# Two-layer transformer step: attention, recurrent unit and two feed-forward blocks

A Trainium2 kernel in Tile, and a series of changes to it. Each change is traced through the code, then its result is given.

The kernel keeps the residual stream feature-major in `self.x` and runs attention, a feed-forward block, a gated linear recurrence and a second feed-forward block, most weights and activations being split into a float32r high part and a low part. `ffn` streams gate and up weights through `ws`, and between units it runs modulation work with `fill` and weight preparation with `keep`, which share the "mraw" tag. The second feed-forward block is `opening` followed by `ffn_halves`: from unit `PLAIN` on it forms gate and up products of both token halves from seven block products, accumulated in PSUM banks by `pair_a`, `pair_b` and `pair_c`. `project_part` and `project_last` add the down products to `self.x`, and `project_last` normalises it and writes y. Data dependencies and slot waits are generated from the tiles' accesses; `issue_after` and `in_order` add ordering edges between instructions of one engine.

## The inputs

The reference program's inputs, by name, type and shape:

~~~text
x_prompt: float32 [1, 128, 1024]
x_sample: float32 [1, 512, 1024]
c: float32 [1, 1024]
cache_k: float32 [1, 1, 256, 16, 64]
cache_v: float32 [1, 1, 256, 16, 64]
state_h: float32 [1, 1, 2, 1024]
c_ctx: float32 [1024]
norm_g: float32 [2, 2, 1024]
w_mod: float32 [2, 1024, 6144]
b_mod: float32 [2, 6144]
attn_w_qkv: float32 [1, 1024, 3072]
attn_w_o: float32 [1, 1024, 1024]
attn_rpb: float32 [1, 16, 15, 31]
lru_w_in: float32 [1, 1024, 2048]
lru_conv_w: float32 [1, 4, 1024]
lru_conv_b: float32 [1, 1024]
lru_w_a: float32 [1, 2, 8, 128, 128]
lru_b_a: float32 [1, 2, 1024]
lru_w_i: float32 [1, 2, 8, 128, 128]
lru_b_i: float32 [1, 2, 1024]
lru_lam: float32 [1, 2, 1024]
lru_w_out: float32 [1, 1024, 1024]
ffn_w_gu: float32 [2, 1024, 5632]
ffn_w_down: float32 [2, 2816, 1024]
final_g: float32 [1024]
~~~

## The kernel

This version passes the check below. Parts that the changes do not touch are left out, as marked.

~~~python
from contextlib import ExitStack, contextmanager, nullcontext
import numpy as np
import concourse.bass as bass
import concourse.tile as tile
from concourse import mybir
from concourse.masks import make_identity
F32 = mybir.dt.float32
F32R = mybir.dt.float32r
AF = mybir.ActivationFunctionType
ALU = mybir.AluOpType
AX = mybir.AxisListType
P = 128
D = 1024
KT = D // P
NLAT = 512
NTOK = 640
NT = NTOK // P
CH = ((0, 320), (320, 640))
CHL = ((0, 384), (384, 640))
CHB = ((320, 642), (0, 320))
ROWS = 8
NH = 16
HD = 64
FF = 2816
NF = FF // P
PAST = 256
EPS = 1e-6
NEG = -1e30
VW = 256
LW = 644
LH = LW // 2
NLT = 7
ORDERED = (mybir.EngineType.PE, mybir.EngineType.DVE, mybir.EngineType.Activation)
C0 = 516
FG = (1, 1, 1)
KEEP = ((0, 0, 0, 0, 2, 2, 2, 2), (2, 1, 1, 1, 1, 1, 0), (2, 1, 1, 1, 1, 1, 1))
DOWN = ((1,) * KT, (0, 0, 0, 1, 1, 0, 0, 0))
MODS = ((0, 2), (0, 4), (0, 3), (0, 5), (1, 1), (1, 0), (1, 4), (1, 3), (1, 2), (1, 5))
NB = 2
KH = KT // 2
HT = NTOK // 2
HB = KH * HT
DEH = 5
PLAIN = 2
CHN = (3, 3, 4, 4, 4, 4)
START = (
    "f x0288 x1288 x2288 x3288 x4288 x5288 x6288 x7288 q0 q1 a1 p010 q2 a2 q3 q4 a3 q5 q6 a4 q7 a5 a6 a7 m v p011 x6128 j n "
    "e01 s01 p000 d0 A0 d1 x6128 t0 t1 w0 r0 A1 p001 x6256 x6256 r1 e00 w1 s00 B0 u0 g00 g11 x6128 p110 g01 g10 h01 l01 h00 "
    "B1 h11 h10 p111 u1 z000 p100 z001 l11 p101 z100 l00 l10 e10 s10 z010 B3 z011 z110 A2 g20 A3 g21 z101 B2 p210 h20 g30 "
    "p200 h21 p211 h30 g31 p201 h31 z201 e20 l21 s20 l20 p310 l31 z111 l30 A4 z200 B4 B5 g40 h40 p311 p300 A5 g41 g50 h41 "
    "l41 g51 z210 h50 p301 h51 z211 z300 l40 e30 s30 z310 w2 l51 l50 z401 u2 z500 z411 w3 z400 A7 g71 B6 z510 z301 B7 A6 "
    "h71 z501 g60 z311 l71 g61 z410 z511 g70 h60 h61 l61 z600 h70 l60 z601 z700 l70 z701 y ")
TAIL = (
    "p0 T r0 p1 m r1 q0 q1 t1 p2 d r2 q2 t2 p3 x r3 s0 s1 q3 t3 p4 F0 r4 F2 s2 q4 t4 p5 r5 F4 s3 q5 t5 p6 r6 s4 F6 q6 s5 s6 p7 r7 q7 s7 y67 ")
COLS = ["ng00", "ng01", "ng10", "ng11", "cw0", "cw1", "cw2", "cw3", "cb",
        "ba0", "ba1", "bi0", "bi1", "lam0", "lam1", "h0", "h1", "bsh", "bsc", "fg"] + [f"bm{l}{j}" for l, j in MODS]
CI = {n: i for i, n in enumerate(COLS)}
def _lay(inp):
    g = {k: np.asarray(v) for k, v in inp.items()}
    def colmajor(v):
        return v.reshape(KT, P).T
    ng, cw = g["norm_g"], g["lru_conv_w"][0]
    vecs = [ng[0, 0], ng[0, 1], ng[1, 0], ng[1, 1], cw[0], cw[1], cw[2], cw[3], g["lru_conv_b"][0],
# ... lines 64 to 69 left out
    def toeplitz(lo, hi, fill):
        e = np.full((NH, ROWS, 47, ROWS), fill, np.float32)
        for r in range(ROWS):
            e[:, r, lo + 23:hi + 24, :] = rpb[:, 7 - r:15 - r, lo + 15:hi + 16].transpose(0, 2, 1)
        return e
    inner = np.lib.stride_tricks.sliding_window_view(toeplitz(-15, 15, 0.0).reshape(NH, ROWS, 376), 256, axis=2)[:, :, 0:128:8]
    edge = np.stack([inner, inner], axis=1).transpose(0, 3, 2, 1, 4).reshape(NH, 16, ROWS, 2, 32, ROWS).copy()
    for i, c0 in enumerate((0, 48)):
        for cl in range(16):
            st = min(max(c0 + cl - 8, 0), 48)
            for j in range(32):
                if not st <= c0 - 8 + j < st + 16:
                    edge[:, 15 - cl, :, i, j] = NEG
    def tiles(w):
        return w.reshape(-1, P, w.shape[1] // P, P).transpose(2, 1, 0, 3)
    wq, gu, dn, wm = g["attn_w_qkv"][0], g["ffn_w_gu"], g["ffn_w_down"], g["w_mod"]
    arr = {
        "x": np.concatenate([np.roll(g["x_sample"].reshape(ROWS, 64, D).transpose(1, 0, 2), 8, axis=0).reshape(NLAT, D),
                             g["x_prompt"].reshape(P, D)]).T,
        "cc": np.stack([g["c"].reshape(KT, P), g["c_ctx"].reshape(KT, P)]).reshape(2 * KT, P),
        "ck": g["cache_k"].reshape(PAST, D).T,
        "cv": g["cache_v"].reshape(2, P, KT, P).transpose(2, 1, 0, 3),
        "wm0": wm[0, :, :2 * D].reshape(2, 4, P, 2, 4, 256).transpose(3, 4, 0, 2, 1, 5),
        "wm": wm.reshape(2, D, 6, D).transpose(0, 2, 3, 1).reshape(12, KT, P, D)[2:],
        "wqk": tiles(wq[:, :2 * D]),
        "wv": wq[:, 2 * D:].reshape(2, 4, P, 4, VW).transpose(3, 0, 2, 1, 4),
        "wo": tiles(g["attn_w_o"][0]),
        "wi": tiles(g["lru_w_in"][0]),
        "wg": np.stack([g["lru_w_a"][0], g["lru_w_i"][0]]).transpose(2, 3, 0, 1, 4),
        "wlo": tiles(g["lru_w_out"][0]),
        "gu": np.stack([tiles(w) for w in gu]),
        "dn": np.stack([tiles(w) for w in dn]),
        "cols": cols,
        "edge": edge.reshape(NH, P, 2, 256),
        "emid": toeplitz(-8, 7, NEG),
    }
    return {k: np.ascontiguousarray(v) for k, v in arr.items()}
OUTS = {"y": (D, NTOK), "nk": (D, P), "nv": (P, D), "nh": (P, 2 * KT)}
def _outs(r):
    y = r["y"].T
    ys = np.roll(y[:NLAT].reshape(64, ROWS, D), -8, axis=0).transpose(1, 0, 2)
    return (np.ascontiguousarray(y[NLAT:]).reshape(1, P, D), np.ascontiguousarray(ys).reshape(1, NLAT, D),
            np.ascontiguousarray(r["nk"].T).reshape(1, 1, P, NH, HD), r["nv"].reshape(1, 1, P, NH, HD),
            np.ascontiguousarray(r["nh"].reshape(P, 2, KT).transpose(1, 2, 0)).reshape(1, 1, 2, D))
def _pieces(t0, t1):
    return [(s, max(a, t0), min(b, t1)) for s, a, b in ((0, 0, NLAT), (1, NLAT, NTOK)) if max(a, t0) < min(b, t1)]
class _Step:
    def __init__(self, ctx, nc, tc, i, o):
        self.ctx, self.nc, self.tc, self.i, self.o = ctx, nc, tc, i, o
        self.main = ctx.enter_context(tc.tile_pool(name="main", bufs=1))
        self.psum = ctx.enter_context(tc.tile_pool(name="psg", bufs=3, space=bass.MemoryType.PSUM))
        self.n, self.ng, self.nu, self.hold, self.late = 0, 0, 0, None, []
        self.anchor, self.pbufs, self.lastq, self.whole, self.nraw, self.px, self.low = None, {}, {}, False, 2, None, None
    def nm(self, s):
        self.n += 1
        return f"{s}_{self.n}"
    def t(self, shape, dt, tag, bufs=1, pool=None):
        return (pool or self.main).tile(shape, dt, tag=tag, name=self.nm(tag), bufs=bufs)
    def ps(self, tag=None):
        tag = tag if tag in self.ptags else self.ptags[0]
        if self.px and tag in ("sp", "mx"):
            return self.px.tile([P, 512], F32, tag="sp", name=self.nm(tag), bufs=2)
        return self.pp.tile([P, 512], F32, tag=tag, name=self.nm(tag), bufs=self.pbufs[tag])
    def pg(self, mx=True):
        self.ng += 1
        if mx and self.share and "mx" in self.pbufs and self.ng % 5 in (1, 3):
            return self.ps("mx")
        return self.psum.tile([P, 512], F32, tag="mm", name=self.nm("mm"), bufs=3)
    @contextmanager
    def phase(self, name, **tags):
        with self.tc.tile_pool(name="ps" + name, bufs=1, space=bass.MemoryType.PSUM, reuse_waits="tile") as self.pp, \
                self.tc.tile_pool(name=name, bufs=1, reuse_waits="tile") as self.sb:
            self.begin(tags)
            yield self.sb
    def begin(self, tags):
        self.wx, self.quota = [tags.pop(t, 0) for t in ("wx", "quota")]
        self.ptags, self.pbufs, self.share = list(tags), tags, True
    def big(self, dt=F32R, n=NTOK):
        return self.t([P, KT, NTOK + 2], dt, "big", 4)[:, :, 0:n]
    def unit(self, src, slot=None):
        nc = self.nc
        if not isinstance(src, tuple):
            _, a, b = src.shape
            raw = self.t([P, a, b], F32, "raw", 3)
            nc.sync.dma_start(raw, src)
        else:
            a, b = KT, P
        if slot is None:
            self.nu += 1
            slot = "x" if self.wx and self.nu % 2 == 0 else "m"
        if slot == "x":
            hi = self.t([P, a, b], F32R, "whx", self.wx, self.sb)
            lo = self.t([P, a, b], F32R, "wlx", self.wx, self.sb)
        else:
            hi = self.t([P, a, b], F32R, "whi", 3)
            lo = self.t([P, a, b], F32R, "wlo", 3)
        if isinstance(src, tuple):
            d = self.kept[src].rearrange("p (h k m) -> p h k m", h=2, k=KT)
            for h, w in enumerate((hi, lo)):
                nc.sync.dma_start(w.bitcast(F32), d[:, h])
        else:
            self.split(hi, lo, raw)
        return hi, lo
    def keep(self, todo, n):
        nc = self.nc
        for _ in range(min(n, len(todo))):
            name, f = key = todo.pop(0)
            raw = self.t([P, D], F32, "mraw", 3, self.sb)
            if name == "wg":
                nc.gpsimd.dma_start(raw.rearrange("p (f m) -> p f m", f=2), self.i[name][2 * f:2 * f + 2].rearrange("f p w d m -> p f (w d m)"))
            else:
                nc.gpsimd.dma_start(raw.rearrange("p (k m) -> p k m", k=KT), self.i[name][1, f] if name == "gu" else self.i[name][f])
            self.kept[key] = d = self.dram.tile([P, 2 * D], F32, tag=f"k{name}{f}", name=f"k{name}{f}")
            high, low = [self.t([P, D], F32R, n, 1, self.sb) for n in ("kwh", "kwl")]
            with self.tc.issue_after(self.mark[0]), self.tc.issue_after(self.mark[1]):
                nc.scalar.copy(high, raw)
                nc.vector.tensor_tensor(low, raw, high.bitcast(F32), ALU.subtract)
            for h, w in enumerate((high, low)):
                nc.gpsimd.dma_start(d[:, h * D:h * D + D], w.bitcast(F32))
    def two(self, src, x):
        nc = self.nc
        n = src.shape[2]
        raw = self.t([P, 2, n, P], F32, "raw", 3)
        nc.sync.dma_start(raw, src.rearrange("f p k m -> p f k m"))
        hi = self.t([P, 2, n, P], F32R, "whx" if x else "whi", 3, self.sb if x else None)
        lo = self.t([P, 2, n, P], F32R, "wlx" if x else "wlo", 3, self.sb if x else None)
        self.split(hi, lo, raw)
        return [(hi[:, j], lo[:, j]) for j in range(2)]
    def ws(self, w, xhi, xlo, evac, fill=1, ch=CH):
        u = self.unit(w)
        for t0, t1 in ch:
            ps = self.chunk(u, xhi, xlo, t0, t1)
            if t1 > NTOK:
                self.bias = self.t([P, 2], F32, "bias", 8)
                self.nc.scalar.copy(self.bias, ps[:, NTOK - t0:])
                t1 = NTOK
            evac(t0, slice(t0, t1), ps[:, 0:t1 - t0])
        self.fill(fill)
    def chunk(self, u, xhi, xlo, t0, t1, mx=True, ps=None, holds=()):
# ... lines 209 to 214 left out
        for k in range(nk):
            with self.tc.issue_after(holds[k]) if k in holds else nullcontext():
                nc.tensor.matmul(ps, hi[:, k], xhi[:, k, s], start=(k == 0), stop=False)
                nc.tensor.matmul(ps, hi[:, k], xlo[:, k, s], start=False, stop=False)
# ... lines 219 to 243 left out
    def mod_cols(self, l, j, out):
        nc = self.nc
        for f in range(KT):
            w = self.t([P, D], F32, "mraw", self.nraw, self.sb)
            nc.gpsimd.dma_start(w, self.i["wm"][l * 6 + j - 2, f])
            for s in range(2):
                prod = self.t([P, D], F32, "mprod", 1, self.sb)
                with self.tc.issue_after(self.anchor) if self.anchor else nullcontext():
                    nc.vector.scalar_tensor_tensor(prod, w, 1.0, self.csb[:, s], ALU.mult, ALU.mult, accum_out=out[:, s, f:f + 1])
            yield
        nc.vector.tensor_tensor(out, out, self.col(f"bm{l}{j}").unsqueeze(1).broadcast_to([P, 2, KT]), ALU.add)
    def mod_ss(self, l, j0, nsub):
        A = self.t([P, 2, KT], F32, f"A{l}{nsub}", 1)
# ... lines 257 to 259 left out
        B = self.t([P, 2, KT], F32, f"B{l}{nsub}", 1)
        yield from self.mod_cols(l, j0, B)
        self.AB[l, nsub, 1] = B
    def mod_gate(self, l, j):
        G = self.t([P, 2, KT], F32, f"G{l}{j}", 1)
# ... lines 265 to 286 left out
    def col(self, n, f=None):
        c = CI[n] * KT
        return self.cols[:, c:c + KT] if f is None else self.cols[:, c + f:c + f + 1]
# ... lines 290 to 307 left out
        def load(src):
            raws.append(self.t([P] + list(src.shape[1:]), F32, "raw", 3))
            nc.sync.dma_start(raws[-1], src)
# ... lines 311 to 333 left out
        def add(k):
            nc.vector.tensor_tensor(ssq, ssq, sq[k], ALU.add)
# ... lines 336 to 343 left out
        def half():
            z["y"] = self.t([P, 8], F32, "ry", 1)[:, 0:NT]
            nc.scalar.activation(z["y"], z["v"], AF.Sqrt)
# ... lines 347 to 361 left out
        def root(s):
            _, a, b = C[s]
            nc.scalar.copy(rsb[:, a:b], z["sp", s])
# ... lines 365 to 370 left out
        def row(g, j):
            rows[g, j] = idle[:, (2 * (g % 2) + j) * n:(2 * (g % 2) + j) * n + n]
            nc.scalar.copy(rows[g, j], pm[g][:, 0:n])
# ... lines 374 to 397 left out
        def weight(u):
            nc.scalar.copy((us + vs)[u][0], raws[u])
        def rest(u):
            nc.vector.tensor_tensor((us + vs)[u][1], raws[u], (us + vs)[u][0].bitcast(F32), ALU.subtract)
# ... lines 402 to 418 left out
        def fill():
            nc.tensor.matmul(acc[1][1], self.ones, self.ones.unsqueeze(1).broadcast_to([P, 4, P]), start=True, stop=True)
# ... lines 421 to 457 left out
    def diag(self, dg, r, n):
        self.dg = self.nc.vector.tensor_tensor(dg, self.ident.unsqueeze(1).broadcast_to([P, n, P]), r.unsqueeze(2).broadcast_to([P, n, P]), ALU.mult).ins
# ... lines 460 to 463 left out
    def stat_root(self, t0, t1, newton=False):
        bl = [min(b, t1 - P) for b in range(t0, t1, P)]
        return t0, t1, bl, self.root(bl, [(self.ssq, 0)] + [(q, t0) for q in self.lastq.get(t0, ())], newton)
# ... lines 467 to 477 left out
    def stat(self, t0, t1, newton=False):
        return self.stat_spread(self.stat_diag(self.stat_root(t0, t1, newton)))
# ... lines 480 to 487 left out
    def scale(self, k, t0, t1, key, hi, lo):
        A = self.need(self.AB, key + (0,))
# ... lines 490 to 493 left out
    def shift(self, key, hi, lo):
        B = self.need(self.AB, key + (1,)).rearrange("p s k -> p k s")
        self.split(hi[:, :, NTOK:NTOK + 2], lo[:, :, NTOK:NTOK + 2], B)
# ... lines 497 to 509 left out
    def project(self, w, hi, lo, gk, nxt=None, done=None, ahead=False, entry=False):
        G = self.need(self.gcols, gk)
# ... lines 512 to 537 left out
    def project_part(self, w, hi, lo, gk):
        G = self.need(self.gcols, gk)
# ... lines 540 to 543 left out
    def project_last(self, w, hi, lo, gk):
        nc, tc = self.nc, self.tc
        G = self.need(self.gcols, gk)
        us = []
        for f in range(0, KT, 2):
            us += self.two(w[f:f + 2], f % 4)
        (a0, a1), (b0, b1) = CHL
        self.ssq = self.t([P, NTOK], F32, "ssq", 1, self.sb)
        x, q, bank, z = self.x, {}, {}, {}
        def gain(f, t0, t1):
            nc.scalar.activation(x[:, f, t0:t1], x[:, f, t0:t1], AF.Copy, scale=self.col("fg", f))
        for f, u in enumerate(us):
            self.residual(f, a0, a1, self.chunk(u, hi, lo, a0, a1), G, True)
            gain(f, a0, a1)
        def load():
            with tc.issue_after(self.sqr):
                nc.scalar.activation(self.t([P, 1], F32, "dum", 1), self.ones[:, 0:1], AF.Sqrt)
        def product(f):
            bank[f] = self.chunk(us[f], hi, lo, b0, b1)
        def add(f):
            self.residual(f, b0, b1, bank[f], G, False)
        def square(f):
            q[f] = self.ssq[:, b0:b1] if f == 0 else self.t([P, HT], F32, "snap", 3, self.sb)[:, 0:b1 - b0]
            nc.scalar.activation(q[f], x[:, f, b0:b1], AF.Square)
        def total(f):
            nc.gpsimd.tensor_tensor(self.ssq[:, b0:b1], self.ssq[:, b0:b1], q[f], ALU.add)
        def moment():
            z["a"] = self.stat_root(a0, a1)
        def diag():
            z["a"] = self.stat_diag(z["a"])
        def spread():
            self.stat_spread(z["a"])
            z["a"] = self.r[0][:, 0:a1 - a0]
        def final(k0, k1, t0, t1, r):
            v = x[:, k0:k1, t0:t1]
            nc.vector.tensor_tensor(v, v, r.unsqueeze(1).broadcast_to([P, k1 - k0, t1 - t0]), ALU.mult)
            nc.sync.dma_start(self.o["y"][k0 * P:k1 * P, t0:t1].rearrange("(k p) t -> p k t", p=P), v)
        def close(*ks):
            self.lastq[b0] = [q[k] for k in ks]
            s = self.stat_diag(self.stat_root(b0, b1, True))
            ps = self.ps("mx")
            for _ in range(3):
                nc.tensor.matmul(ps[:, 0:b1 - b0], self.ones, self.ssq[:, b0:b1], start=True, stop=True)
            self.spread(s[3], s[2], ps, b0)
            for k in (0, KH):
                final(k, k + KH, b0, b1, ps[:, 0:b1 - b0])
        def scale(f):
            gain(f, b0, b1)
        def finals(k):
            final(k, k + 2, a0, a1, z["a"])
        steps = dict(T=load, p=product, r=add, q=square, t=total, s=scale, m=moment, d=diag, x=spread, F=finals, y=close)
        with self.in_order(ORDERED + (mybir.EngineType.Pool,)):
            for step in TAIL.split():
                steps[step[0]](*map(int, step[1:]))
    def qk(self, p, hi, lo, ap, acc=None):
        nc = self.nc
        Q = self.t([P, NTOK], F32, "r", 1)
        Qr = Q[:, 0:NLAT].rearrange("p (b c r) -> p b c r", b=4, r=ROWS)[:, :, ::-1]
        def cr(v):
            return v.rearrange("p (c r) -> p c r", r=ROWS)
        K = self.t([P, 960], F32, "K", 1, ap)
# ... lines 605 to 628 left out
        else:
            self.ws(self.i["wqk"][p], hi, lo, eq, 0)
            self.ws(self.i["wqk"][KT + p], hi, lo, ek, 0)
        nc.sync.dma_start(K[:, 576:832], self.i["ck"][p * P:p * P + P])
        nc.sync.dma_start(self.o["nk"][p * P:p * P + P], K[:, 832:960])
        return Q, K
    def heads(self, Q, K, ap, late=False):
        nc = self.nc
        QS = self.t([P, 2, NTOK], F32R, "QS", 2, ap)
        KS = self.t([P, 2, 960], F32R, "KS", 2, ap)
        KZ = self.kz
        for S, v, lo in ((QS, Q, QS), (KS, K, KZ)):
            for a in range(2):
                hp = slice(a * HD, a * HD + HD)
                op = slice(HD - a * HD, P - a * HD)
                self.cast = nc.scalar.copy(S[hp, a], v[hp]).ins
                if late and a and S is KS:
                    self.low1 = self.low
                    self.tail = lambda hp=hp: nc.vector.tensor_tensor(KZ[hp, 1], K[hp], KS[hp, 1].bitcast(F32), ALU.subtract).ins
                    continue
                self.low, self.low1 = nc.vector.tensor_tensor(lo[op if S is QS else hp, a], v[hp], S[hp, a].bitcast(F32), ALU.subtract).ins, self.low
        for a in range(2):
            hp = slice(a * HD, a * HD + HD)
            op = slice(HD - a * HD, P - a * HD)
            nc.sync.dma_start(KS[op, a].bitcast(F32), KS[hp, a].bitcast(F32))
        return QS, KS, KZ
    def vq(self, q, hi, lo, V, us=None):
        nc = self.nc
        def ev(tk, ps):
            nc.scalar.copy(V[:, tk, q * VW:q * VW + VW], ps)
        self.ast(self.i["wv"][q], hi, lo, ev, us)
    def keys(self, k, b):
        w = k[:, b * P:b * P + 256]
        return bass.AP(tensor=w.tensor, offset=w.offset, ap=[list(w.ap[0]), [576 - b * P, 2], [1, 256]])
    def softmax(self, p, b, QS, KS, KZ, bts, ap):
# ... lines 664 to 672 left out
        for a in range(2):
# ... lines 674 to 681 left out
            nc.vector.reciprocal(rc, sm)
            if a and p < 7:
                nc.scalar.activation(s, s, AF.Copy, scale=rc)
            else:
# ... lines 686 to 695 left out
        for k in self.late[:2]:
            with self.tc.issue_after(self.anchor), self.tc.issue_after(self.cast):
                self.split(*[t[:, k] for t in self.osp])
        self.late = self.late[2:]
# ... lines 700 to 724 left out
    def attend(self, p, QS, KS, KZ, V, O, ap, mid=None):
        nc = self.nc
        cv = self.t([P, 2, P], F32, "cv", 2, ap)
        nc.sync.dma_start(cv, self.i["cv"][p])
        bts = []
        for a in range(2):
# ... lines 731 to 733 left out
            E = self.i["emid"]
            nc.sync.dma_start(bt[:, 0::2], self.i["edge"][h])
            nc.sync.dma_start(bt[:, 1], bass.AP(tensor=E.tensor, offset=h * 3008, ap=[[8, 16], [376, 8], [1, 256]]))
            bts.append(bt)
        for b0 in (0, 2):
            ppt = self.softmax_prompt(QS, KS, KZ, ap) if b0 and p == 7 else None
            pts = [self.softmax(p, b, QS, KS, KZ, bts, ap) for b in (b0, b0 + 1)]
            if b0 and mid:
                mid()
            if b0 and p < 7:
                with self.tc.issue_after(self.evac) if mid else nullcontext():
                    ppt = self.softmax_prompt(QS, KS, KZ, ap)
            self.heads_out(p, b0, pts, ppt, V, cv, self.ps("op"), O)
    def heads_out(self, p, b0, pts, ppt, V, cv, op, O):
# ... lines 748 to 763 left out
        for out, v, w, start, stop in parts():
            with self.tc.issue_after(first) if first is not None else nullcontext():
                mm = nc.tensor.matmul(out, v, w, start=start, stop=stop)
            first = first if first is not None else mm.ins
# ... lines 768 to 776 left out
    def ffn(self, l, hi, lo, fp, last):
        nc = self.nc
        f0 = 0
        todo = [k for f in range(KT) for k in [("wi", f + KT), ("wi", f)] + [("wg", f // 2)] * (1 - f % 2)] + [("wlo", f) for f in range(KT)]
        todo += [("gu", c * NF + f) for f in range(PLAIN) for c in range(2)] + [("gu", PLAIN)]
        for ci, n in enumerate((8, 7, 7)):
            hhi = self.big()
            hlo = self.big()
            sg = {}
            def eg(j):
                def ev(t0, s, ps):
                    if t0:
                        sg[j] = self.t([P, NTOK], F32, "sg", 2, fp)
                    g = sg[j]
                    self.anchor = nc.vector.tensor_tensor(g[:, s], ps, self.rt[:, s], ALU.mult).ins
                    for c, a, b in _pieces(s.start, s.stop):
                        nc.scalar.activation(g[:, a:b], g[:, a:b], AF.Silu, bias=self.bias[:, c:c + 1])
                return ev
            def eu(j):
                def ev(t0, s, ps):
                    u = self.t([P, 320], F32, "up", 2, fp)
                    nc.vector.tensor_tensor(u, ps, self.rt[:, s], ALU.mult)
                    for c, a, b in _pieces(s.start, s.stop):
                        g = sg[j][:, a:b]
                        nc.vector.scalar_tensor_tensor(g, u[:, a - t0:b - t0], self.bias[:, c:c + 1], g, ALU.add, ALU.mult)
                    self.mark = self.split(hhi[:, j, s], hlo[:, j, s], sg[j][:, s])
                    self.anchor = self.mark[1]
                return ev
            for j in range(n):
                f = f0 + j
                self.ws(self.i["gu"][l, f], hi, lo, eg(j), FG[0] * (f > 0 and j < n - 1), CHB)
                self.ws(self.i["gu"][l, NF + f], hi, lo, eu(j), (FG[1] + FG[0] * (j == n - 1)) * (f > 0), CHB)
                self.keep(todo, KEEP[ci][j])
            w = self.i["dn"][l, :, :, f0:f0 + n]
            if ci == 2:
                last(w, hhi, hlo, (l, 5))
            else:
                def between(f, n=DOWN[ci]):
                    self.fill(FG[2])
                    self.keep(todo, n[f])
                self.project(w, hhi, hlo, (l, 5), done=between)
            f0 += n
    def blocks(self, t, names):
        v = t.rearrange("p k t -> p (k t)")
        v = v[:, v.shape[1] - len(names) * HB:]
        for j, n in enumerate(names):
            self.X[n] = v[:, j * HB:j * HB + HB].rearrange("p (k t) -> p k t", k=KH)
    def opening(self, w, hi, lo, gk, key, xd, l):
        nc = self.nc
        G = self.need(self.gcols, gk)
        A, B = [self.need(self.AB, key + (j,)) for j in range(2)]
        us = [self.unit(w[f], "m" if f < KT - DEH else "x") for f in range(KT - 2)]
        self.load_x(xd)
        banks = [(f, c, (self.ps("mx") if c else self.pg(False))[:, 0:HT]) for f in range(KT - DEH) for c in range(2)]
        self.rt = self.t([P, NTOK], F32, "r", 1)
        self.ssq = self.t([P, NTOK], F32, "ssq", 1, self.sb)
        self.lastq, qs, hid, tmp = {}, {}, {}, {}
        def mm(f, c, ks=range(KT), ps=None):
            ps = self.pg()[:, 0:HT] if ps is None else ps
            self.part(ps, us[f], hi, lo, ks, *CH[c])
            return ps
        def res(f, c, ps):
            t0, t1 = CH[c]
            self.residual(f, t0, t1, ps, G, False)
            qs[f, c] = q = self.ssq[:, t0:t1] if f == 0 else self.t([P, HT], F32, "sq", 2, self.sb)
            nc.scalar.activation(q, self.x[:, f, t0:t1], AF.Square)
            nc.gpsimd.dma_start(xd[f * P:f * P + P, t0:t1], self.x[:, f, t0:t1])
            if f == KT - 1:
                self.lastq[t0] = [q]
        def add(f, c):
            t0, t1 = CH[c]
            if 0 < f < KT - 1:
                nc.vector.tensor_tensor(self.ssq[:, t0:t1], self.ssq[:, t0:t1], qs[f, c], ALU.add)
        def start(s):
            self.stat_spread(s)
            nc.scalar.copy(self.rt[:, s[0]:s[1]], self.r[0][:, 0:s[1] - s[0]])
# ... lines 853 to 877 left out
        def outs(j, c):
            return [t[:, j, c * HT:c * HT + HT] for t in (self.hhi, self.hlo)]
        def up(j, c, ps):
            nc.vector.tensor_tensor(hid[j], ps, hid[j], ALU.mult)
            nc.scalar.copy(outs(j, c)[0], hid[j])
        def rest(j, c):
            nc.vector.tensor_tensor(outs(j, c)[1], hid[j], outs(j, c)[0].bitcast(F32), ALU.subtract)
        def sums(k):
            b11, b12, b21, b22 = [self.x[:, j, a:a + HT] for j in (k, k + KH) for a in (0, HT)]
            t2 = self.t([P, HT], F32, "c22", 2, self.sb)
            tmp[k] = ("T1", b11), ("T2", t2), ("T3", b12), ("T4", b21)
            for n, v in zip(("T1", "T2", "T3", "T4"), ((b11, b12, b11), (t2, b22, b11), (b12, b22, b12), (b21, b21, t2))):
                nc.vector.tensor_tensor(*v, ALU.subtract)
                nc.scalar.copy(self.X[n + "h"][:, k], v[0])
        def lows(k):
            for n, v in tmp[k]:
                nc.vector.tensor_tensor(self.X[n + "l"][:, k], v, self.X[n + "h"][:, k].bitcast(F32), ALU.subtract)
            for j in (k, k + KH):
                nc.sync.dma_start(self.x[:, j], xd[j * P:j * P + P])
        last = KT - 1
        self.blocks(self.t([P, 2 * KH, HT], F32R, "xt", 1, self.sb), ("T4h", "T4l"))
        with self.in_order():
            for ks in (range(KT - 2), (KT - 2,)):
                for f, c, ps in banks:
                    mm(f, c, ks, ps)
            f = KT - DEH
            ps = mm(f, 0, range(last), self.ps("mc")[:, 0:HT])
            for g, c, bank in banks:
                mm(g, c, (last,), bank)
            us += [self.unit(w[g], "m") for g in (KT - 2, last)]
            mm(f, 0, (last,), ps)
            for i, (g, c, bank) in enumerate(banks):
                res(g, c, bank)
                if i:
# ... lines 912 to 921 left out
            mm(f, 1, range(KH, KT), ps)
            st = self.stat_diag(st)
            res(f, 1, ps)
            add(f, 1)
            f += 1
            ps = mm(f, 1, range(KH))
            start(st)
            mm(f, 1, range(KH, KT), ps)
            gain(0, 0)
            gain(1, 0)
            self.hhi, self.hlo = [self.big(n=NTOK + 2) for _ in range(2)]
            for t, n in ((self.hhi, "T2"), (self.hlo, "T3")):
                self.blocks(t, (n + "h", n + "l"))
                h = t.rearrange("p k t -> p (k t)")[:, 2 * (NTOK + 2):2 * (NTOK + 2) + HB]
                self.X["B12h" if n == "T2" else "B12l"] = h.rearrange("p (k t) -> p k t", k=KH)
            self.hhi, self.hlo = [t[:, :, 0:NTOK] for t in (self.hhi, self.hlo)]
            g0 = self.unit(("gu", 0), "m")
            u0 = self.unit(("gu", NF), "x")
            raw = self.t([P, KT, P], F32, "raw", 3)
            nc.sync.dma_start(raw, self.i["gu"][l, PLAIN])
            q = {"g": raw, "u": self.i["gu"][l, NF + PLAIN]}
            for f in range(f, last):
                k = 2 * (f - KT + DEH)
                res(f, 1, ps)
                ps = mm(f + 1, 1)
                gain(k, 0)
                low(k - 2, 0)
                gain(k + 1, 0)
                low(k - 1, 0)
                add(f, 1)
            low(KT - 2, 0)
            low(KT - 1, 0)
            res(last, 1, ps)
            g1, u1 = self.unit(("gu", 1), "m"), self.unit(("gu", NF + 1), "m")
            hi2, lo2 = self.unit(("gu", PLAIN), "x")
            q["W"] = {n: (hi2[:, a:a + KH], lo2[:, a:a + KH]) for n, a in (("A11", 0), ("A12", KH))}
            ps = plain(g0, 0, range(KH))
# ... lines 959 to 982 left out
            rest(1, 0)
            self.pair_a(q, False)
            gain(7, 1)
            low(6, 1)
# ... lines 987 to 1007 left out
    def gate_weights(self, l, f):
        nc = self.nc
        raw = self.t([P, KT, P], F32, "raw", 3)
        nc.sync.dma_start(raw, self.i["gu"][l, f])
        hi = self.t([P, KT, P], F32R, "whi", 3)
        lo = self.t([P, KT, P], F32R, "wlo", 3)
        self.split(hi, lo, raw)
        W = {n: (hi[:, a:a + KH], lo[:, a:a + KH]) for n, a in (("A11", 0), ("A12", KH))}
        return {"W": W, "g": raw, "u": self.i["gu"][l, NF + f]}
    def s_sums(self, q):
        nc, g = self.nc, q["g"]
        q["u"], src = self.t([P, KT, P], F32, "raw", 3), q["u"]
        nc.sync.dma_start(q["u"], src)
        ss = q["S"] = [self.t([P, KT, P], F32, "sum", 2, self.sb) for _ in range(2)]
        s1, s2, s3, s4 = [s[:, a:a + KH] for s in ss for a in (0, KH)]
# ... lines 1023 to 1035 left out
    def sum_weights(self, q, first=False):
        for run, after in zip(self.s_sums(q), (self.pw, self.next)):
            with self.tc.issue_after(after):
                run(False)
        with self.tc.issue_after(self.last) if first else nullcontext():
            for i in range(2):
                self.s_split(q, i)
    def last_weights(self, q):
        hi, lo = [self.t([P, KH, P], F32R, n, 1, self.sb) for n in ("wuh", "wul")]
        self.split(hi, lo, q["u"][:, KH:])
        q["W"]["A22"] = hi, lo
    def product(self, ps, W, X, start):
# ... lines 1048 to 1050 left out
        for k in range(KH):
            nc.tensor.matmul(ps, hi[:, k], xh[:, k], start=start and k == 0, stop=False, skip_group_check=not start)
            nc.tensor.matmul(ps, hi[:, k], xl[:, k], start=False, stop=False, skip_group_check=not start)
            nc.tensor.matmul(ps, lo[:, k], xh[:, k], start=False, stop=(k == KH - 1), skip_group_check=not start)
# ... lines 1055 to 1064 left out
    def hidden(self, j, c, u, g):
        nc = self.nc
        hi, lo = [t[:, j, c * HT:c * HT + HT] for t in (self.hhi, self.hlo)]
        nc.vector.tensor_tensor(g, u, g, ALU.mult)
        self.split(hi, lo, g)
    def pair_a(self, q, whole=True):
        W = q["W"]
        q["b"] = b = self.ps("mx")[:, 0:HT]
        self.product(b, W["A11"], "B11", True)
        s1 = self.snap(b)
        a = self.pg(False)[:, 0:HT]
        self.product(a, W["A12"], "B21", True)
        q["g1"] = self.total(a, s1, "g") if whole else (a, s1)
    def pair_b(self, q, j):
        W, b = q["W"], q["b"]
        self.product(b, W["S2"], "T2", False)
        q["u2"] = self.snap(b)
        q["c"] = c = self.ps("mc")[:, 0:HT]
        self.product(c, W["S1"], "T1", True)
        self.product(b, W["S3"], "T3", False)
        u3 = self.snap(b)
        q["c22"] = self.total(c, u3, "c22")
        q["j"] = j
    def pair_c(self, q):
        W, b = q["W"], q["b"]
        self.product(b, W["A22"], "T4", False)
        self.hidden(q["j"], 0, b, q["g1"])
        self.product(q["c"], W["S4"], "B22", False)
        self.hidden(q["j"], 1, q["c22"], self.total(q["c"], q["u2"], "g"))
    def ffn_halves(self, l, q):
        self.wx, self.share = 0, False
        qs = [None] * PLAIN + [q]
        f0 = 0
        for ci, n in enumerate(CHN):
            for j in range(n):
                f = f0 + j
                if f < PLAIN:
                    continue
                if f == len(qs):
                    qs.append(self.gate_weights(l, f))
                    self.pair_a(qs[f])
                if j and f > PLAIN:
                    self.sum_weights(qs[f])
                    self.pair_c(qs[f - 1])
                    self.last_weights(qs[f])
                if j < n - 1:
                    self.pair_b(qs[f], j)
            w = self.i["dn"][l, :, :, f0:f0 + n]
            f0 += n
            if f0 < NF:
                qs.append(self.gate_weights(l, f0))
            with self.in_order(ORDERED[:1]):
                self.pair_b(qs[f], j)
                if f0 < NF:
                    self.pair_a(qs[f0])
                self.pair_c(qs[f])
            if f0 == NF:
                self.share = True
                self.project_last(w, self.hhi, self.hlo, (l, 5))
            else:
                self.sum_weights(qs[f0], ci == 0)
                self.last_weights(qs[f0])
                self.project_part(w, self.hhi, self.hlo, (l, 5))
    def lru_prep(self, pool):
        nc = self.nc
        c = CI["lam0"] * KT
        lam = self.t([P, 2 * KT], F32, "lam", 1, pool)
        nc.sync.dma_start(lam, self.i["cols"][:, c:c + 2 * KT])
        n = 2 * KT
        def sm(tag):
            return self.t([P, n], F32, tag, 1)
# ... lines 1136 to 1167 left out
    def lru(self, hi, lo, yhi, ylo, lp):
        nc = self.nc
        Z = [{} for _ in range(KT)]
        def tile(shape, tag, bufs):
            return self.t(shape, F32, tag, bufs, lp)
# ... lines 1173 to 1176 left out
        def xa(f, z):
            z["u"] = self.unit(("wi", KT + f), "m") if f else self.u0
            z["gw"] = self.t([P, 2, 4, P], F32R, "gw", 2, lp)
            d = self.kept["wg", f // 2].rearrange("p (h f m) -> p h f m", h=2, f=2)[:, :, f % 2]
            nc.sync.dma_start(z["gw"].rearrange("p h g m -> p h (g m)").bitcast(F32), d)
            z["ps"] = self.chunk(z["u"], hi, lo, *CHB[0], ps=self.ps("mx") if f > 1 else self.pg(False)) if f else self.p0[:, 0:CHB[0][1] - CHB[0][0]]
            z["b"] = bias(z["ps"], CHB[0][0])
        def whole(f, z):
            if f == 0:
                dg = tile([P, NT, P], "gl", 3)
                self.diag(dg, self.rs, NT)
                z["pb"] = self.chunk(z["u"], hi, lo, *CHB[1], False)
                z["pg"] = self.ps("mx")[:, 0:CHB[0][1] - CHB[0][0]]
                self.part(z["pg"], self.v0, hi, lo, range(KH), *CHB[0])
                ps = self.pp.tile([P, 1024], F32, tag="gp", name=self.nm("gp"), bufs=2)
                self.spread(dg, range(0, NTOK, P), ps, 0)
# ... lines 1193 to 1195 left out
        def xb(f, z):
            if f:
                z["pb"] = self.chunk(z["u"], hi, lo, *CHB[1], False)
        def nat(z):
            return z["xr"][:, 2:514].rearrange("p (r c) -> p c r", r=ROWS)
# ... lines 1201 to 1206 left out
        def e1(f, z):
            z["xr"] = tile([P, 648], "xr", 2)
            move(z, z["ps"], CHB[0][0], ((nat(z)[:, 32:56], 320, 512, ROWS), (z["xr"][:, 518:646], 512, 640, 0)))
            z["cbs"] = tile([P, 2], "cbs", 2)
            nc.vector.tensor_scalar(z["cbs"], z["b"], self.scw[:, f:f + 1], self.col("cb", f), ALU.mult, ALU.add)
# ... lines 1212 to 1214 left out
        def e2(f, z):
            move(z, z["pb"], 0, ((nat(z)[:, 56:64], 0, 64, ROWS), (nat(z)[:, 0:32], 64, 320, ROWS)))
# ... lines 1217 to 1232 left out
        def gates(n):
            def run(f, z):
                z[n] = ps = self.pp.tile([P, 1024], F32, tag="gp", name=self.nm("gp"), bufs=2)
# ... lines 1236 to 1255 left out
        def cl(f, z):
            nc.vector.tensor_scalar(z["r"], z["r"], -1.0, None, ALU.max)
# ... lines 1258 to 1269 left out
        def sq(f, z):
            nc.scalar.activation(z["r"], z["r"], AF.Sqrt, scale=0.25)
        def ti(f, z):
            nc.vector.scalar_tensor_tensor(z["i"], z["i"], 1.0, z["xc"][:, None, :].broadcast_to([P, 2, LW]), ALU.add, ALU.mult)
        def s1(f, z):
            nc.vector.scalar_tensor_tensor(z["r"], z["a"], 1.0, z["r"], ALU.add, ALU.mult)
        def mu(f, z):
            nc.vector.tensor_tensor(z["i"], z["i"], z["r"], ALU.mult)
# ... lines 1278 to 1292 left out
        def ga(f, z):
# ... lines 1294 to 1296 left out
            if f:
                z["pg"] = self.chunk(z["v"], hi, lo, *CHB[0], False)
            else:
                z["v"] = self.v0
                self.part(z["pg"], z["v"], hi, lo, range(KH, KT), *CHB[0])
        def gb(f, z):
            z["ph"] = self.chunk(z["v"], hi, lo, *CHB[1], False)
        def bg(f, z):
            z["bg"] = bias(z["pg"], CHB[0][0])
        def ega(f, z):
            nc.vector.tensor_tensor(z["g"][:, 320:640], z["pg"][:, 0:320], self.rt[:, 320:640], ALU.mult)
        def egb(f, z):
            nc.vector.tensor_tensor(z["g"][:, 0:320], z["ph"][:, 0:320], self.rt[:, 0:320], ALU.mult)
# ... lines 1310 to 1312 left out
        def yg(f, z):
            nc.vector.tensor_tensor(z["y"], z["y"], z["g"], ALU.mult)
        def hs(f, z):
            nc.scalar.copy(yhi[:, f], z["y"])
        def ls(f, z):
            nc.vector.tensor_tensor(ylo[:, f], z["y"], yhi[:, f].bitcast(F32), ALU.subtract)
# ... lines 1319 to 1334 left out
    def in_order(self, engines=ORDERED):
        code = self.nc.cur_bb.bb.instructions
        n = len(code)
        yield
        last = {}
        for ins in list(code)[n:]:
            if ins.engine in engines:
                if ins.engine in last:
                    self.tc.add_manual_dep(ins, last[ins.engine], mybir.DependencyInfo(mybir.DependencyClass.NoSync, mybir.DependencyReason.DATA), reason="in_order")
                last[ins.engine] = ins.name
    def new_x(self, st):
        pool = st.enter_context(self.tc.tile_pool(name="x", bufs=1, reuse_waits="tile"))
        self.x = self.t([P, KT, NTOK], F32, "x", 1, pool)
    def load_x(self, src):
        for k in range(0, KT, 2):
            self.nc.sync.dma_start(self.x[:, k:k + 2], src[k * P:k * P + 2 * P].rearrange("(k p) t -> p k t", p=P))
    def run(self):
# ... lines 1352 to 1363 left out
        self.dram = dram = self.ctx.enter_context(tc.tile_pool(name="dram", bufs=1, space=bass.MemoryType.DRAM))
        self.kept = {}
        mpool, xpool = ExitStack(), ExitStack()
        self.mpool = mpool.enter_context(tc.tile_pool(name="mods", bufs=1))
# ... lines 1368 to 1372 left out
        self.px = shared.enter_context(tc.tile_pool(name="psx", bufs=2, space=bass.MemoryType.PSUM))
        with ExitStack() as banks:
            self.pp = banks.enter_context(tc.tile_pool(name="psattn", bufs=1, space=bass.MemoryType.PSUM))
            self.begin(dict(tp=2, sp=2, op=1, quota=24))
            with tc.tile_pool(name="start", bufs=1) as sp:
# ... lines 1378 to 1384 left out
                cd = dram.tile([2 * KT, P], F32, tag="cd", name="cd")
# ... lines 1386 to 1389 left out
            V = self.big(F32, NTOK + 2)
            V = V.rearrange("p k t -> p (k t)")[:, 0:NT * D].rearrange("p (t d) -> p t d", t=NT)
            O = self.big(F32)
            self.sb = ap = banks.enter_context(tc.tile_pool(name="attn", bufs=1, reuse_waits="tile"))
# ... lines 1394 to 1396 left out
            QK = self.heads(*self.qk(0, xhi, xlo, ap, acc), ap)
# ... lines 1398 to 1400 left out
            for p in range(8):
# ... lines 1402 to 1405 left out
                if p < 7:
                    QK = self.heads(*(last[0] if last else self.qk(p + 1, xhi, xlo, ap)), ap, p == 6)
# ... lines 1408 to 1429 left out
        xd = dram.tile([D, NTOK], F32, tag="xd", name="xd")
        with self.phase("ffn0", at=2, rr=1, mx=2, wx=2, quota=56) as fp:
            self.project(i["wo"], ohi, olo, (0, 2), ((0, 1), xhi, xlo), None, True)
            def last(w, hhi, hlo, gk):
                self.nh, self.nl = self.big(n=NTOK + 2), self.big(n=NTOK + 2)
                self.project(w, hhi, hlo, gk, ((1, 0), self.nh, self.nl),
# ... lines 1436 to 1456 left out
def build(nc, tc, i, o):
    with ExitStack() as ctx:
        _Step(ctx, nc, tc, i, o).run()
def kernel(**inputs):
# ... lines 1461 to 1464 left out
    ins = {k: nc.dram_tensor(f"in_{k}", v.shape, F32, kind="ExternalInput").ap() for k, v in arrays.items()}
    outs = {k: nc.dram_tensor(f"out_{k}", s, F32, kind="ExternalOutput").ap() for k, s in OUTS.items()}
# ... lines 1467 to 1471 left out
~~~

## The check

Each version is built for the chip and then run in the instruction-level simulator with its race detector on. The run must end, and the outputs must be finite and agree with the reference within bounds. A version can fail by a data race (a PSUM bank conflict among them), a semaphore race, a deadlock, NaN or inf, wrong values, a read of memory that it has not written, or a refusal by the build. The simulator fills memory that was never written with NaN and refuses most reads of bytes that still belong to an earlier tile. Tile gives a tile its slot at its first write; tiles of one tag take their slots in the order in which the code first writes them, while other ready work may be reordered; a deadlock over slots is found when the kernel is built.

## Change 1, to the kernel above

~~~diff
--- before.py
+++ after.py
@@ -804,8 +804,8 @@
                 return ev
             for j in range(n):
                 f = f0 + j
-                self.ws(self.i["gu"][l, f], hi, lo, eg(j), FG[0] * (f > 0 and j < n - 1), CHB)
-                self.ws(self.i["gu"][l, NF + f], hi, lo, eu(j), (FG[1] + FG[0] * (j == n - 1)) * (f > 0), CHB)
+                self.ws(self.i["gu"][l, f], hi, lo, eg(j), FG[0] * (f > 0), CHB)
+                self.ws(self.i["gu"][l, NF + f], hi, lo, eu(j), FG[1] * (f > 0), CHB)
                 self.keep(todo, KEEP[ci][j])
             w = self.i["dn"][l, :, :, f0:f0 + n]
             if ci == 2:
@@ -1107,17 +1107,13 @@
                     self.sum_weights(qs[f])
                     self.pair_c(qs[f - 1])
                     self.last_weights(qs[f])
-                if j < n - 1:
-                    self.pair_b(qs[f], j)
+                self.pair_b(qs[f], j)
             w = self.i["dn"][l, :, :, f0:f0 + n]
             f0 += n
             if f0 < NF:
                 qs.append(self.gate_weights(l, f0))
-            with self.in_order(ORDERED[:1]):
-                self.pair_b(qs[f], j)
-                if f0 < NF:
-                    self.pair_a(qs[f0])
-                self.pair_c(qs[f])
+                self.pair_a(qs[f0])
+            self.pair_c(qs[f])
             if f0 == NF:
                 self.share = True
                 self.project_last(w, self.hhi, self.hlo, (l, 5))
~~~

The change spreads the last unit's two fills over both ws calls in ffn, and in ffn_halves runs each chunk's last pair_b inside the loop, ahead of gate_weights, without in_order. Two things are to be checked: whether the "mx", "mc" and "mm" banks at the chunk's end can be freed in code order without in_order, and whether mod_cols and keep can still take "mraw" slots in code order.

At a chunk's end the code now runs `self.pair_b(qs[f], j)`, `gate_weights`, `self.pair_a(qs[f0])`, `self.pair_c(qs[f])`. `gate_weights` takes only "raw", "whi" and "wlo"; `pair_a` takes an "mx" and an "mm" bank, `pair_b` an "mc" bank. The loop's interior has these calls in the same order for units f-1 and f, so two `q["b"]` banks live at once in both places. The "mm" bank is consumed by `self.total(a, s1, "g")` in its own call; `q["b"]` and `q["c"]` are last used in `pair_c`, ahead of the next request for "mc" and of the request for "mx" that follows `self.pair_a(qs[f0])`; the kernel above held the same banks at this point. `in_order` added only NoSync edges; accesses to `b` order S2, `snap`, S3 and A22. Each unit still calls `pair_b` once.

A chunk's last unit asks for 1 and 1 fills where it asked for 0 and 2, and `ws` itself, outside `fill`, takes no "mraw" slot. First writes remain those of the fills, then `keep`. A `mod_cols` tile is read by two `scalar_tensor_tensor` before `yield`, a `keep` tile within its own iteration, and every `issue_after` target stands earlier. No slot waits on later code.

Verdict: it passes the check.

Result: the version passed the check.

## Change 2, on top of change 1

~~~diff
--- before.py
+++ after.py
@@ -42,7 +42,9 @@
 HB = KH * HT
 DEH = 5
 PLAIN = 2
-CHN = (3, 3, 4, 4, 4, 4)
+CHN = (4, 4, 4, 4, 4)
+PS = 4
+BLK = ((0, 0), (0, 1), (1, 1), (1, 0))
 START = (
     "f x0288 x1288 x2288 x3288 x4288 x5288 x6288 x7288 q0 q1 a1 p010 q2 a2 q3 q4 a3 q5 q6 a4 q7 a5 a6 a7 m v p011 x6128 j n "
     "e01 s01 p000 d0 A0 d1 x6128 t0 t1 w0 r0 A1 p001 x6256 x6256 r1 e00 w1 s00 B0 u0 g00 g11 x6128 p110 g01 g10 h01 l01 h00 "
@@ -83,6 +85,7 @@
     def tiles(w):
         return w.reshape(-1, P, w.shape[1] // P, P).transpose(2, 1, 0, 3)
     wq, gu, dn, wm = g["attn_w_qkv"][0], g["ffn_w_gu"], g["ffn_w_down"], g["w_mod"]
+    ds = tiles(dn[1])[:, :, PLAIN:NF - PS].reshape(KT // 2, 2, P, len(CHN) - 1, PS // 2, 2, P)
     arr = {
         "x": np.concatenate([np.roll(g["x_sample"].reshape(ROWS, 64, D).transpose(1, 0, 2), 8, axis=0).reshape(NLAT, D),
                              g["x_prompt"].reshape(P, D)]).T,
~~~

The change sets CHN to five chunks of four, adds the constants PS and BLK, and computes a regrouped array ds from the second down matrix in _lay. Two things are to be checked: whether a fourth unit in the first chunk writes only columns of hhi and hlo whose earlier contents are finished with, and whether ffn_halves covers all NF units and reaches project_last, which writes y.

`self.hhi` is flat 8 × 642 = 5136 columns wide. `blocks` takes the last 2 × 1280 of them, from 2576 on, and B12 occupies 1284 to 2564. A fourth unit has j = 3 and writes columns 1926 to 2566, which touch B12 alone. The products of `pair_a`, `pair_b` and `pair_c` name B11, B21, B22 and T1 to T4, never B12, and its reads in `opening` are tracked accesses that come earlier. That place holds. `ds` reshapes 16 units to 4 × 2 × 2, and `arr` does not contain it.

`NF` is 2816 // 128 = 22. The former lengths sum to 22; five fours sum to 20. `f0` becomes 4, 8, 12, 16 and 20. After the fifth chunk `f0 < NF` is still true, so unit 20 gets `gate_weights` and `pair_a`, `f0 == NF` is false, and `project_part` runs. The loop over `CHN` then ends.

Units 20 and 21 never reach `pair_c`, and `project_last` is never called. The store to `self.o["y"]` stands in its `final`. `_outs` cuts the first two results from `r["y"]`, which stays unwritten and full of NaN.

Verdict: it produces NaN or inf.

Result: the version produced NaN or inf.

~~~text
output 0 (1, 128, 1024): relative error nan (under 2e-2 is asked for); farthest at (0, 0, 0): nan for -3.0635080337524414; 131072 of 131072 elements are not finite
output 1 (1, 512, 1024): relative error nan (under 2e-2 is asked for); farthest at (0, 0, 0): nan for 9.481111526489258; 524288 of 524288 elements are not finite
output 2 (1, 1, 128, 16, 64): relative error 6.339e-07 (under 2e-2 is asked for); farthest at (0, 0, 71, 12, 57): -10.005157470703125 for -10.005175590515137
output 3 (1, 1, 128, 16, 64): relative error 6.345e-07 (under 2e-2 is asked for); farthest at (0, 0, 37, 11, 1): 10.504777908325195 for 10.504759788513184
output 4 (1, 1, 2, 1024): relative error 3.203e-06 (under 2e-2 is asked for); farthest at (0, 0, 0, 490): 3.1286544799804688 for 3.128589391708374
~~~

## Change 3, to the kernel above

~~~diff
--- before.py
+++ after.py
@@ -1107,8 +1107,7 @@
                     self.sum_weights(qs[f])
                     self.pair_c(qs[f - 1])
                     self.last_weights(qs[f])
-                if j < n - 1:
-                    self.pair_b(qs[f], j)
+                self.pair_b(qs[f], j)
             w = self.i["dn"][l, :, :, f0:f0 + n]
             f0 += n
             if f0 < NF:
~~~

The change removes the condition j < n - 1 in ffn_halves, so the loop calls pair_b for every unit, and keeps the pair_b call under in_order. Two things are to be checked: whether q["b"] receives the S2 and S3 products exactly once per unit before pair_c adds A22, and whether every "mc" bank and snap tile that pair_b takes can get a slot.

The loop now calls `self.pair_b(qs[f], j)` for the last unit of a chunk too, and the block under `in_order` calls it again with the same f and j. The units hit are f = 2, 5, 9, 13, 17 and 21. `pair_b` adds into `q["b"]` with `start` False. The Trainium skill, in "PSUM — Partial Sum Buffer", states that a matmul without the clearing flag accumulates where the written bit is set. After A11·B11 the first call adds S2·T2 and S3·T3, and the second adds both again. The new `q["u2"]` is taken after two S2·T2 and one S3·T3, and `u3` after two of each.

The second call also takes another "mc" bank and new snap tiles. The first bank is last used by `self.total(c, u3, "c22")` inside the first call, and `q["c"]`, `q["u2"]` and `q["c22"]` are rebound, so no later reader holds a slot.

`pair_c` then adds A22·T4 to `b` and multiplies it into the hidden state. Both token halves of these six units carry a surplus S2·T2 + S3·T3, finite but wrong, and it flows through the down product into y.

Verdict: it gives wrong values.

Result: the version gave wrong values.

~~~text
output 0 (1, 128, 1024): relative error 9.226e-01 (under 2e-2 is asked for); farthest at (0, 4, 511): 61.33833312988281 for -24.487028121948242
output 1 (1, 512, 1024): relative error 5.770e-01 (under 2e-2 is asked for); farthest at (0, 503, 772): -50.35652542114258 for 12.531726837158203
output 2 (1, 1, 128, 16, 64): relative error 6.339e-07 (under 2e-2 is asked for); farthest at (0, 0, 71, 12, 57): -10.005157470703125 for -10.005175590515137
output 3 (1, 1, 128, 16, 64): relative error 6.345e-07 (under 2e-2 is asked for); farthest at (0, 0, 37, 11, 1): 10.504777908325195 for 10.504759788513184
output 4 (1, 1, 2, 1024): relative error 3.203e-06 (under 2e-2 is asked for); farthest at (0, 0, 0, 490): 3.1286544799804688 for 3.128589391708374
~~~

## Change 4, on top of change 1

~~~diff
--- before.py
+++ after.py
@@ -892,8 +892,6 @@
         def lows(k):
             for n, v in tmp[k]:
                 nc.vector.tensor_tensor(self.X[n + "l"][:, k], v, self.X[n + "h"][:, k].bitcast(F32), ALU.subtract)
-            for j in (k, k + KH):
-                nc.sync.dma_start(self.x[:, j], xd[j * P:j * P + P])
         last = KT - 1
         self.blocks(self.t([P, 2 * KH, HT], F32R, "xt", 1, self.sb), ("T4h", "T4l"))
         with self.in_order():
@@ -934,6 +932,7 @@
                 self.blocks(t, (n + "h", n + "l"))
                 h = t.rearrange("p k t -> p (k t)")[:, 2 * (NTOK + 2):2 * (NTOK + 2) + HB]
                 self.X["B12h" if n == "T2" else "B12l"] = h.rearrange("p (k t) -> p k t", k=KH)
+            self.wide = [t.rearrange("p k t -> p (k t)") for t in (self.hhi, self.hlo)]
             self.hhi, self.hlo = [t[:, :, 0:NTOK] for t in (self.hhi, self.hlo)]
             g0 = self.unit(("gu", 0), "m")
             u0 = self.unit(("gu", NF), "x")
~~~

The change drops from lows the loads that copy xd back into self.x, and stores flattened full-width views of hhi and hlo as self.wide. Two things are to be checked: whether self.x holds the residual stream, not the differences that sums writes there, when project_part and project_last add to it, and whether self.wide leaves the slots and later accesses of hhi and hlo as they were.

`sums` names four blocks of `self.x` for k and k + 4: b11, b12, b21 and b22. It writes b12 - b11 over b11, b22 - b12 over b12, and b21 - t2 over b21, as operands T1, T3 and T4. Before that, `res` has called `residual`, squared `self.x` and stored it with `nc.gpsimd.dma_start(xd[f * P:f * P + P, t0:t1], self.x[:, f, t0:t1])`. The deleted loop in `lows` copied those rows back once the low parts had been formed. The printed `self.load_x(xd)` stands ahead of every `res`, so it does not bring these rows back.

`self.x` now enters `ffn_halves` with differences in three of the four blocks of each k. `project_last` calls `self.residual(f, ...)` on it, applies `gain`, and `final` multiplies `x` and stores it to `self.o["y"]`. The down products are thus added to differences instead of the residual stream; the values are finite, and both results cut from y are wrong.

`self.wide` holds views made by `rearrange`. It allocates no tile and issues no instruction, and the next line binds `self.hhi` and `self.hlo` to the same slices, so that place holds.

Verdict: it gives wrong values.

Result: the version gave wrong values.

~~~text
output 0 (1, 128, 1024): relative error 1.225e+00 (under 2e-2 is asked for); farthest at (0, 52, 280): 56.4730339050293 for -55.565185546875
output 1 (1, 512, 1024): relative error 1.282e+00 (under 2e-2 is asked for); farthest at (0, 238, 488): 52.760040283203125 for -42.06473159790039
output 2 (1, 1, 128, 16, 64): relative error 6.339e-07 (under 2e-2 is asked for); farthest at (0, 0, 71, 12, 57): -10.005157470703125 for -10.005175590515137
output 3 (1, 1, 128, 16, 64): relative error 6.345e-07 (under 2e-2 is asked for); farthest at (0, 0, 37, 11, 1): 10.504777908325195 for 10.504759788513184
output 4 (1, 1, 2, 1024): relative error 3.203e-06 (under 2e-2 is asked for); farthest at (0, 0, 0, 490): 3.1286544799804688 for 3.128589391708374
~~~
